# A change to a kernel

A Trainium2 kernel in raw Bass. Each change is traced through the code before it is run; then its result is given, and at the end why.

## The inputs

From the reference program:

~~~python
D_MODEL = 1024
BATCH = 1
SEQ = 512
DEPTH = 1
D_RNN = 1280
N_RNN_BLOCKS = 10
RNN_BLOCK = D_RNN // N_RNN_BLOCKS
RNN_CONV_WIDTH = 4
LRU_C = 8.0
N_HEADS = 8
HEAD_DIM = 128
D_ATTN = N_HEADS * HEAD_DIM
Q_BLOCK = 128
D_FF = 3 * D_MODEL
FFN_CONV_WIDTH = 3
RMS_EPS = 1e-6
SPLIT_SIZES = (D_RNN, D_RNN, D_ATTN, D_ATTN, D_ATTN, N_HEADS, 2 * D_MODEL)
D_IN = sum(SPLIT_SIZES)
N_MOD = 6
kernel_name = "hybrid_rglru_fox_convffn_adaln"
_drawn_inputs = setup_inputs
def setup_inputs(seed: int = 0) -> dict:
    key = jax.random.key(seed)
    ks = iter(jax.random.split(key, 40))
    nrm = lambda shape, s: jax.random.normal(next(ks), shape, jnp.float32) * s
    L = DEPTH
    a0 = jax.random.uniform(next(ks), (L, D_RNN), jnp.float32, 0.9, 0.999)
    return {
        "x": nrm((BATCH, SEQ, D_MODEL), 1.0),
        "c": nrm((BATCH, D_MODEL), 1.0),
        "w_ada": nrm((L, D_MODEL, N_MOD * D_MODEL), D_MODEL ** -0.5),
        "b_ada": nrm((L, N_MOD * D_MODEL), 0.01),
        "g_norm1": 1.0 + nrm((L, D_MODEL), 0.02),
        "w_in": nrm((L, D_MODEL, D_IN), D_MODEL ** -0.5),
        "w_rnn_conv": nrm((L, RNN_CONV_WIDTH, D_RNN), RNN_CONV_WIDTH ** -0.5),
        "b_rnn_conv": nrm((L, D_RNN), 0.01),
        "w_lru_a": nrm((L, N_RNN_BLOCKS, RNN_BLOCK, RNN_BLOCK), RNN_BLOCK ** -0.5),
        "b_lru_a": nrm((L, D_RNN), 0.01),
        "w_lru_i": nrm((L, N_RNN_BLOCKS, RNN_BLOCK, RNN_BLOCK), RNN_BLOCK ** -0.5),
        "b_lru_i": nrm((L, D_RNN), 0.01),
        "lru_lambda": jnp.log(a0) - jnp.log1p(-a0),
        "b_fgate": 3.0 + nrm((L, N_HEADS), 0.1),
        "w_proj_rnn": nrm((L, D_RNN, D_MODEL), D_RNN ** -0.5),
        "w_proj_attn": nrm((L, D_ATTN, D_MODEL), D_ATTN ** -0.5),
        "w_out": nrm((L, D_MODEL, D_MODEL), D_MODEL ** -0.5),
        "g_norm2": 1.0 + nrm((L, D_MODEL), 0.02),
        "w_ffn_up": nrm((L, D_MODEL, 2 * D_FF), D_MODEL ** -0.5),
        "w_ffn_conv": nrm((L, FFN_CONV_WIDTH, D_FF), FFN_CONV_WIDTH ** -0.5),
        "b_ffn_conv": nrm((L, D_FF), 0.01),
        "w_ffn_down": nrm((L, D_FF, D_MODEL), D_FF ** -0.5),
        "w_ada_final": nrm((D_MODEL, 2 * D_MODEL), D_MODEL ** -0.5),
        "b_ada_final": nrm((2 * D_MODEL,), 0.01),
        "g_final": 1.0 + nrm((D_MODEL,), 0.02),
    }
def setup_inputs(seed=0):
    import zlib
    import numpy as np
    out = dict(_drawn_inputs(seed))
    spreads = {}
    factors = {'b_ada': 3.691,
     'g_norm1': 5.088,
     'b_rnn_conv': 8.0,
     'b_lru_a': 35.389,
     'b_lru_i': 31.582,
     'b_fgate': 64.0,
     'g_norm2': 4.952,
     'b_ffn_conv': 37.322,
     'b_ada_final': 5.46,
     'g_final': 9.714}
    for name, (base, spread) in spreads.items():
        noise = np.random.default_rng([zlib.crc32(name.encode()), seed]).standard_normal(out[name].shape)
        drawn = base * np.exp(spread * noise) if base else spread * noise
        out[name] = __import__('jax').numpy.asarray(drawn.astype(out[name].dtype))
    for name, factor in factors.items():
        out[name] = (out[name] * factor).astype(out[name].dtype)
    return out
~~~

## The kernel

This version passes the check below. Parts that the changes do not touch are left out, as marked.

~~~python
import concourse.bass as bass
from concourse import mybir
from contextlib import ExitStack
FP32 = mybir.dt.float32
F32R = mybir.dt.float32r
BF16 = mybir.dt.bfloat16
ACT = mybir.ActivationFunctionType
ALU = mybir.AluOpType
AX_X = mybir.AxisListType.X
ds = bass.ds
P = 128
T = 512
NB = T // P
D = 1024
KD = D // P
DR = 1280
NR = DR // P
H = 8
DFF = 3 * D
NF = DFF // P
EPS = 1e-6
LRU_C = 8.0
MASKED = -1e30
RING = 2
# ... lines 25 to 28 left out
COL_FL = COL_Q + 3 * D
COL_MR = COL_FL + H
COL_MA = COL_MR + D
C_RNN = 0
C_MIX = C_RNN + NR
# ... lines 34 to 40 stand in the diff
V_BADA = 0
V_G1 = V_BADA + 5 * KD
V_CW = V_G1 + KD
V_ROWS_A = V_CW + 4 * NR
V_CB = V_ROWS_A
V_BA, V_BI, V_LAM = V_CB + NR, V_CB + 2 * NR, V_CB + 3 * NR
V_G2 = V_LAM + NR
V_ROWS_B = V_G2 + KD
V_FW = V_ROWS_B
V_FB = V_FW + 3 * NF
V_END = V_FB + NF
M_SH1, M_SC1, M_GT1, M_SH2, M_SC2 = (KD * v for v in range(5))
N_COLS, N_START = 10, 4
def hybrid_block(nc, x, c, w_ada, b_ada, g_norm1, w_in, w_rnn_conv, b_rnn_conv, w_lru_a, b_lru_a,
# ... lines 55 to 58 left out
    with ctx:
        def sem(name):
            return ctx.enter_context(nc.semaphore(name))
# ... lines 62 to 64 left out
        def at(name, kb, shape, dtype=FP32):
            return nc.alloc_sbuf_tensor_at(name, shape, dtype, offset=base + int(kb * KB))
        HI, LO = 0, 1
        h = at("h", 0, [P, 2, KD, T], F32R)
        wsplit = at("wsplit", 32, [P, RING, 2, 2048], F32R)
        wraw = at("wraw", 64, [P, RING, 2048])
# ... lines 71 to 77 stand in the diff
        yatt = at("yatt", 112, [P, 2, H, T], F32R)
        x1_nat = at("x1_nat", 128, [P, NB, D])
# ... lines 80 to 94 left out
        ada_diag = at("ada_diag", 178, [P, T])
# ... lines 96 to 100 left out
        ada2_diag = at("ada2_diag", 106, [P, T])
        ada2_diag_last = at("ada2_diag_last", 124, [P, T])
        ada2_split = at("ada2_split", 108, [P, 2, T], F32R)
        ada2_raw = [at("ada2_raw0", 120, [P, 4, T]), at("ada2_raw1", 136, [P, 4, T])]
        pt = at("pt", 160, [P, 2, 1280], F32R)
        vh = at("vh", 170, [P, 2, NB, 2 * P], F32R)
# ... lines 107 to 116 stand in the diff
        wraw_x = at("wraw_x", 80, [P, 2, 2048])
        wsplit_x = at("wsplit_x", 0, [P, 2, 2, 2048], F32R)
        act_x = at("act_x", 144, [P, 4, 2, T], F32R)
        bc = at("bc", 178, [P, 3, D])
        g_rows = at("g_rows", 190, [P, D])
# ... lines 122 to 128 left out
        ident = at("ident", 200, [P, P])
        ones = at("ones", 200.5, [P, P])
        identb = at("identb", 201, [P, P], BF16)
        maskb = at("maskb", 201.25, [P, P], BF16)
        vec = at("vec", 201.5, [P, V_END])
        mod = at("mod", 203, [P, 5 * KD])
# ... lines 135 to 139 left out
        def cols(a, n):
            return small[:, a:a + n]
        cact, csig, ccol = cols(0, KD), cols(8, KD), cols(152, KD)
# ... lines 143 to 160 stand in the diff
        w_adf_v = w_ada_final.rearrange("(k p) n -> p k n", p=P)
        w_pr_v = w_proj_rnn[0].rearrange("(k p) n -> p k n", p=P)
        w_pa_v = w_proj_attn[0].rearrange("(k p) n -> p k n", p=P)
        w_out_v = w_out[0].rearrange("(k p) n -> p k n", p=P)
# ... lines 165 to 168 left out
        x_v = x[0].rearrange("(b p) d -> p b d", p=P)
# ... lines 170 to 174 left out
        w_loaded = [sem(f"w_loaded{s}") for s in range(RING)]
        c_loaded = sem("c_loaded")
# ... lines 177 to 184 stand in the diff
        out_stored = sem("out_stored")
        w_hi = sem("w_hi")
        w_lo = sem("w_lo")
        w_used = sem("w_used")
        tile0 = sem("tile0")
# ... lines 190 to 205 left out
        xT_copied = sem("xT_copied")
        gs_done = sem("gs_done")
# ... lines 208 to 212 left out
        ada_mm = sem("ada_mm")
        ada_pick = sem("ada_pick")
        ada_sum = sem("ada_sum")
        ada_out = sem("ada_out")
# ... lines 217 to 257 left out
        mb_mul = sem("mb_mul")
        mb_add = sem("mb_add")
# ... lines 260 to 276 stand in the diff
        fconv0 = sem("fconv0")
        fconv_tap = sem("fconv_tap")
        fgelu = sem("fgelu")
        act_done = sem("act_done")
# ... lines 281 to 297 left out
        def landed(c0, i=0, stride=2):
            return 16 * (c0 // 2 + 1) + 8 * stride * i
# ... lines 300 to 306 stand in the diff
        S_AT = [(2, 0), (4, 0), (2, P), (3, 0)]
        S_ORDER = (0, 2, 3, 1)
# ... lines 309 to 311 left out
        PT_AT = {0: (5, 0, 0), 1: (6, 0, 4 * P), 3: (6, 3 * P, 7 * P), 2: (4, 2 * P, 8 * P)}
        SCALE = float(P) ** -0.5
# ... lines 314 to 317 left out
        def _(sp):
            def load(c0, i, src, k, n, stride=2):
                s = c0 % 2
                sp.wait_ge(w_lo, c0 + 1 + stride * i)
                sp.dma_start(wraw[:, s, 0:k * n].rearrange("p (k n) -> p k n", k=k), src)\
                  .then_inc(w_loaded[s], 16)
            def load_ada(idx, src, raw=(ada_raw[:, 0], ada_raw[:, 1])):
# ... lines 325 to 332 stand in the diff
                if n >= 6:
                    sp.wait_ge(ada_mm, 1)
                sp.dma_start(ada_first[:, n % 6],
                             cols_of(w_ada_v, T * (n // 2), T)[:, 4 * (n % 2):4 * (n % 2) + 4, :])\
# ... lines 337 to 341 left out
            for b in range(NB):
                sp.dma_start(x_nat[:, b], x_v[:, b]).then_inc(x_loaded[b], 16)
# ... lines 344 to 366 left out
            def load_nF(i4):
                row = nF_dram.rearrange("(a h) t -> a (h t)", a=1)[:, ds(i4 * (T // 2), 2 * T)]
                sp.dma_start(nFb[:, :, :].rearrange("p h t -> p (h t)"), row.broadcast_to([P, 2 * T]))\
                  .then_inc(nF_loaded, 16)
            load(C_ATT, 0, cols_of(w_in_v, COL_Q, 256), KD, 256)
            load(C_ATT + 1, 0, cols_of(w_in_v, COL_K, 256), KD, 256)
            load(C_ATT + 2, 0, cols_of(w_in_v, COL_V, 256), KD, 256)
            sp.wait_ge(fl_step, 6)
# ... lines 375 to 380 stand in the diff
                load_ada2(i4 // 2 + 3)
                load(C_ATT, i4, cols_of(w_in_v, COL_Q + 64 * i4, 256), KD, 256, 1)
                load(C_ATT + 1, i4, cols_of(w_in_v, COL_K + 64 * i4, 256), KD, 256, 1)
                load(C_ATT + 2, i4, cols_of(w_in_v, COL_V + 64 * i4, 256), KD, 256, 1)
                sp.wait_ge(s_add, 2 * i4)
                load_nF(i4)
            for i in range(1, H // 2):
                load_step(4 * i)
                if i < H // 2 - 1:
                    load_ada2(2 * i + 4)
# ... lines 391 to 401 stand in the diff
            load_up(0)
            for idx in range(10, 12):
                load_up(idx - 9)
                load_ada(idx, cols_of(w_ada_v, T * idx, T))
            with sp.Fori(3, 7) as i:
# ... lines 407 to 415 left out
            sp.wait_ge(act_lo, 8)
# ... lines 417 to 421 left out
            for b in range(NB):
                for half in range(2):
                    sp.wait_ge(o_done, 2 * b + half + 1)
                    cs = slice(T * half, T * half + T)
# ... lines 426 to 443 left out
        def _(ae):
            def hi(c0, i=0, n=2048, stride=2):
                s = c0 % 2
                ae.wait_ge(w_loaded[s], landed(c0, i, stride))
                ae.wait_ge(w_used, c0 + 1 + stride * i)
                ae.activation(wsplit[:, s, HI, 0:n], wraw[:, s, 0:n], ACT.Copy).then_inc(w_hi, 1)
# ... lines 450 to 467 left out
            for b in range(NB):
                ae.wait_ge(x_loaded[b], 16)
                ae.activation(sq1[:, b], x_nat[:, b], ACT.Square, accum_out=ss1[:, b:b + 1])\
                  .then_inc(ms1_sum, 1)
# ... lines 472 to 479 stand in the diff
            ae.activation(fws[:, HI].rearrange("p k h -> p (k h)"),
                          fw[:, :, :].rearrange("p k h -> p (k h)"), ACT.Copy).then_inc(fw_hi, 1)
            hi(C_RNN)
            for k in range(KD):
                ae.wait_ge(h_tmp, k + 1)
                ae.activation(h[:, HI, k], htmp[:, k % 2], ACT.Identity,
                              bias=mod[:, M_SH1 + k:M_SH1 + k + 1]).then_inc(h_hi, 1)
# ... lines 487 to 490 left out
            def conv_first(i, t):
# ... lines 492 to 497 left out
                ae.activation(xc[:, t], ps[:, t, :], ACT.Identity,
                              scale=vec[:, ds(V_CW + 3 * NR + t + 2 * i, 1)],
                              bias=vec[:, ds(V_CB + t + 2 * i, 1)]).then_inc(conv0, 1)
# ... lines 501 to 506 left out
            def gates_first(i):
                ae.wait_ge(gate_mm, 4 * i + 4)
                wait_from(ae, scan_done, 2 * i)
                for t in range(2):
                    ae.activation(ig[:, t], ps[:, 6 + t, :], ACT.Sigmoid,
                                  bias=vec[:, ds(V_BI + t + 2 * i, 1)]).then_inc(sig_done, 1)
                for t in range(2):
                    ae.activation(rg[:, t], ps[:, 4 + t, :], ACT.Sigmoid,
                                  bias=vec[:, ds(V_BA + t + 2 * i, 1)]).then_inc(sig_done, 1)
# ... lines 516 to 644 left out
            probs_hi(last, 0)
            hi(C_PRA + 1)
# ... lines 647 to 682 stand in the diff
                             (g_rows[:, :], g_final.rearrange("(a n) -> a n", a=1))):
                ae.dma_start(dst, src.broadcast_to([P, src.shape[1]])).then_inc(bc_loaded, 16)
            def down_hi(c0, i=0):
                s = c0 % 2
                ae.wait_ge(w_gated, c0 - C_DOWN + 1 + 2 * i)
                ae.wait_ge(w_used, c0 + 1 + 2 * i)
                ae.activation(wsplit[:, s, HI], wraw[:, s], ACT.Copy).then_inc(w_hi, 1)
                for u in range(2):
                    n = 2 * (c0 - C_DOWN) + u
                    ae.wait_ge(act_done, n + 1 + 4 * i)
                    ae.activation(act_s[:, 2 * (c0 % 2) + u, HI], act[:, n + 4 * i], ACT.Copy)\
                      .then_inc(act_hi, 1)
            def up_step(i, following, weights=True):
                if weights:
                    hi(C_UP + 1, i)
                for t in range(2):
                    if t == 0:
                        ae.wait_ge(tile0, first(C_UP, i))
                    else:
                        ae.wait_ge(w_used, whole(C_UP, i))
                    wait_from(ae, fgelu, 2 * i + t - 1)
                    ae.activation(cv[:, t], ps[:, t, :], ACT.Identity,
                                  scale=vec[:, ds(V_FW + 2 * NF + t + 2 * i, 1)],
                                  bias=vec[:, ds(V_FB + t + 2 * i, 1)]).then_inc(fconv0, 1)
                following(i)
                for t in range(2):
                    wait_from(ae, act_done, 2 * i + t - 1)
                    ae.wait_ge(fconv_tap, 4 * i + 2 * t + 2)
                    ae.activation(gg[:, t], cv[:, t], ACT.Gelu_apprx_tanh).then_inc(fgelu, 1)
# ... lines 712 to 736 left out
        def _(ve):
            F = FP32
            def lo(c0, i=0, n=2048, stride=2):
                s = c0 % 2
                ve.wait_ge(w_hi, c0 + 1 + stride * i)
                ve.tensor_tensor(wsplit[:, s, LO, 0:n], wraw[:, s, 0:n],
                                 wsplit[:, s, HI, 0:n].bitcast(F), ALU.subtract).then_inc(w_lo, 1)
# ... lines 744 to 766 left out
            def ada_halves(idx, acc, split):
                ve.wait_ge(ada_mm, idx)
                ve.wait_ge(ada_part, 8 * (idx - N_START) + ADA_FIRST + 8)
                ve.tensor_copy(split[:, HI], acc[:, :]).then_inc(ada_hl, 1)
# ... lines 771 to 776 left out
            def ada2(idx, k0, k1):
                ada_some(idx, k0, k1, ada2_raw, ada2_acc)
            def ada2_halves(idx):
                ada_halves(idx, ada2_acc, ada2_split)
# ... lines 781 to 798 stand in the diff
                ve.tensor_tensor(row, ps[:, 6, :], row, ALU.add).then_inc(ada_out, 1)
            newton_n = 0
            def newton(r, m):
                nonlocal newton_n
                t = newton_t[:, 0:r.shape[1]]
                for step in (lambda: ve.scalar_tensor_tensor(t, r, -0.5, r, ALU.mult, ALU.mult),
                             lambda: ve.tensor_tensor(t, t, m, ALU.mult),
                             lambda: ve.scalar_tensor_tensor(r, t, 1.5, r, ALU.add, ALU.mult)):
                    step().then_inc(newton_step, 1)
                    newton_n += 1
                    ve.wait_ge(newton_step, newton_n)
            ve.sem_inc(w_lo, RING)
# ... lines 811 to 947 left out
            for d in (13, 11, 9, 7, 5, 3, 1):
                lam_do(ve.tensor_tensor(lam_p, lam_p, lam_u, ALU.mult))
                lam_do(ve.tensor_scalar(lam_p, lam_p, 2.0 / d, None, ALU.add))
            lam_do(ve.tensor_tensor(lam_p, lam_p, lam_t, ALU.mult))
            lam_do(ve.tensor_scalar(lam_u, lam, -1.0, 0.0, ALU.mult, ALU.max))
            lam_do(ve.tensor_tensor(lam_p, lam_p, lam_u, ALU.add))
# ... lines 954 to 960 stand in the diff
            i = NR // 2 - 1
            lo(C_MIX + 1, 0, KD * P)
# ... lines 963 to 970 left out
            def gate_product(j, c0, i=0):
                ve.wait_ge(sigr_done, j + 1)
                ve.wait_ge(w_used, whole(c0, i))
# ... lines 974 to 1013 left out
            def scores_add(i, t):
                if t == 0:
                    ve.wait_ge(nF_loaded, 16 * i)
                for turn, qb in enumerate(S_ORDER):
                    n = P * (qb + 1)
                    bank, a = S_AT[qb]
# ... lines 1020 to 1032 left out
            def probs_lo(i, t):
                for g, (bank, a, n, to) in enumerate(PT_EVAC):
                    ve.wait_ge(pt_hi, 6 * (i - 1) + 3 * t + g + 1)
                    ve.tensor_tensor(pt[:, LO, to:to + n], ps[:, bank, a:a + n],
                                     pt[:, HI, to:to + n].bitcast(F), ALU.subtract).then_inc(pt_lo, 1)
            def y_lo(i, t):
                ve.wait_ge(ya_hi, 2 * (i - 1) + t + 1)
                ve.tensor_tensor(yatt[:, LO, 2 * (i - 1) + t], ps[:, 7, :],
                                 yatt[:, HI, 2 * (i - 1) + t].bitcast(F), ALU.subtract).then_inc(ya_lo, 1)
            def att_step(i, sums=True):
                a, b = 2 * i + 4, 2 * i + 5
                scores_add(i, 0)
                lo(C_ATT, i, stride=4)
# ... lines 1046 to 1052 stand in the diff
                y_lo(i, 0)
                probs_lo(i, 1)
                if sums:
# ... lines 1056 to 1062 left out
                if sums:
                    ada2(a, 7, 8)
                    ada2_halves(a)
                    ada2(b, 0, 3)
# ... lines 1067 to 1073 stand in the diff
                    ada2_halves(b)
                v_lo(i, 1)
            lo(C_ATT + 1)
# ... lines 1077 to 1082 left out
            ada2(4, 7, 8)
            ada2_halves(4)
# ... lines 1085 to 1091 stand in the diff
            v_lo(0, 1)
            with ve.Fori(1, H // 2 - 1) as i:
                att_step(i)
            att_step(H // 2 - 1, sums=False)
# ... lines 1096 to 1101 left out
            probs_lo(last, 0)
            lo(C_PRA + 1)
# ... lines 1104 to 1112 stand in the diff
                    if t == 0:
                        ve.wait_ge(tile0, first(C_PRA + cc))
                    else:
                        ve.wait_ge(w_used, whole(C_PRA + cc))
                    ve.wait_ge(siga_done, jt + 1)
                    ve.tensor_tensor(mt[:, t], ps[:, 2 * (cc % 2) + t, :], sig_a[:, jt], ALU.mult)\
                      .then_inc(mb_mul, 1)
                    ve.wait_ge(mb_mul, jt + 1)
                    ve.tensor_tensor(mt[:, t], mt[:, t], merged_a[:, jt], ALU.add).then_inc(mb_add, 1)
                for t in range(2):
                    jt = 2 * cc + t
# ... lines 1124 to 1174 stand in the diff
                w = wraw[:, s].rearrange("p (u n) -> p u n", u=2)
                ve.tensor_tensor(w, w, bc[:, 0:1].broadcast_to([P, 2, D]), ALU.mult).then_inc(w_gated, 1)
            def gate_down_x(n):
                ve.wait_ge(wx_loaded[n], 16)
                w = wraw_x[:, n].rearrange("p (u n) -> p u n", u=2)
                ve.tensor_tensor(w, w, bc[:, 0:1].broadcast_to([P, 2, D]), ALU.mult).then_inc(wx_gated, 1)
            def down_lo_x(n):
# ... lines 1182 to 1184 left out
                for u in range(2):
                    ve.wait_ge(actx_hi, 2 * n + u + 1)
                    ve.tensor_tensor(act_x[:, 2 * n + u, LO], act[:, NF - 4 + 2 * n + u],
                                     act_x[:, 2 * n + u, HI].bitcast(F), ALU.subtract).then_inc(actx_lo, 1)
# ... lines 1189 to 1196 left out
            def up_step(i, following, idx=None, weights=True):
                if weights:
                    lo(C_UP + 1, i)
                for t in range(2):
                    if t == 1 and idx is not None:
                        ada(idx)
                    ve.wait_ge(fconv0, 2 * i + t + 1)
                    for d in range(1, 3):
                        if d > 1:
                            ve.wait_ge(fconv_tap, 4 * i + 2 * t + d - 1)
                        ve.scalar_tensor_tensor(cv[:, t, d:T], ps[:, t, 0:T - d],
                                                vec[:, ds(V_FW + (2 - d) * NF + t + 2 * i, 1)],
                                                cv[:, t, d:T], ALU.mult, ALU.add).then_inc(fconv_tap, 1)
                following(i)
                for t in range(2):
                    ve.wait_ge(fgelu, 2 * i + t + 1)
                    if t == 0:
                        ve.wait_ge(tile0, first(C_UP + 1, i))
                    else:
                        ve.wait_ge(w_used, whole(C_UP + 1, i))
                    ve.tensor_tensor(act[:, 2 * i + t], gg[:, t], ps[:, 2 + t, :], ALU.mult)\
# ... lines 1218 to 1224 stand in the diff
            ve.wait_ge(ada_out, 16)
            ve.scalar_tensor_tensor(bc[:, 2], bc[:, 2], 1.0, g_rows[:, :], ALU.add, ALU.mult).then_inc(bc_done, 1)
            with ve.Fori(7, NF // 2 - 1) as i:
                up_step(i, lambda i: lo(C_UP + 2, i))
# ... lines 1229 to 1244 left out
            for b in range(NB):
                for half in range(2):
                    n, cs = 2 * b + half, slice(T * half, T * half + T)
# ... lines 1248 to 1267 left out
        def _(te):
            def mm3(dst, lhs, rhs, start, stop):
                te.matmul(dst, lhs(LO), rhs(HI), start=start, stop=False)
                te.matmul(dst, lhs(HI), rhs(LO), start=False, stop=False)
                return te.matmul(dst, lhs(HI), rhs(HI), start=False, stop=stop)
            def w_tile(s, k, t, n):
                return lambda part: wsplit[:, s, part, k * n + P * t:k * n + P * t + P]
            def features(x_, k):
                return lambda part: x_[:, part, k]
            def project(c0, x_, bank, t, n=256, kk=KD, ready=None):
                for k in range(kk):
                    if ready:
                        ready(k)
                    ins = mm3(ps[:, bank, :], w_tile(c0 % 2, k, t, n), features(x_, k), k == 0, k == kk - 1)
                return ins
            def project2(c0, x_, bank, ready):
                for k in range(KD):
                    ready(k)
                    for t in range(2):
                        ins = mm3(ps[:, bank + t, :], w_tile(c0 % 2, k, t, 256), features(x_, k),
                                  k == 0, k == KD - 1)
                        if k == KD - 1:
                            ins.then_inc(tile0 if t == 0 else w_used, 1)
# ... lines 1291 to 1303 left out
            def keep_clock(n, bank=0):
                for _ in range(n):
                    te.matmul(ps[:, bank, 0:P], ones[:, :], ident[:, :], start=True, stop=True)
# ... lines 1307 to 1492 left out
            def pra_first(k0, k1, t):
                for k in range(k0, k1):
                    te.wait_ge(ya_lo, k + 1)
                    ins = mm3(ps[:, t, :], w_tile(C_PRA % 2, k, t, 256), features(yatt, k), k == 0, k == KD - 1)
# ... lines 1497 to 1508 left out
            for t in range(2):
                pra_first(H - 1, H, t).then_inc(tile0 if t == 0 else w_used, 1)
            for cc in range(1, 4):
                te.wait_ge(w_lo, whole(C_PRA + cc))
                for t in range(2):
                    jt = 2 * cc + t
                    if cc == 1:
                        te.wait_ge(s_add, 4 * H)
# ... lines 1517 to 1569 stand in the diff
            with te.Fori(7, NF // 2) as i:
                up_step(i)
            def down_half(s, u, b, half, start, stop):
                return mm3(ps[:, 2 * b + half, :], lambda part: act_s[:, 2 * s + u, part, P * b:P * b + P],
                           lambda part: wsplit[:, s, part, D * u + T * half:D * u + T * half + T], start, stop)
            def down_chunk(c0, i=0, start=False):
                te.wait_ge(w_lo, whole(c0, i))
                te.wait_ge(act_lo, 2 * (c0 - C_DOWN) + 2 + 4 * i)
                for u in range(2):
                    for b in (2, 3, 0, 1):
                        if start and u == 0 and b == 2:
                            te.wait_ge(ada_out, 16)
                        if start and u == 0 and b == 0:
                            te.wait_ge(act_done, NF)
                        for half in range(2):
                            ins = down_half(c0 % 2, u, b, half, start and u == 0, False)
# ... lines 1586 to 1597 left out
            for b in range(NB):
                for half in range(2):
                    for u in range(2):
                        down_half((C_END - 1) % 2, u, b, half, False, False)
                    for n in range(2):
# ... lines 1603 to 1605 left out
                        for u in range(2):
                            ins = down_half_x(n, u, b, half, n == 1 and u == 1)
# ... lines 1608 to 1625 left out
~~~

## The check

Each version is built for the chip and then run in the instruction-level simulator with its race detector on. The run must end, and the outputs must be finite and agree with the reference within bounds. A version can fail by a data race, a semaphore race, a deadlock, NaN or inf, wrong values, a read of memory that it has not written, or a refusal by the build. The simulator fills memory that was never written with NaN and refuses most reads of bytes that still belong to an earlier tile.

## Change 1, to the kernel above

~~~diff
--- before.py
+++ after.py
@@ -34,7 +34,7 @@
 C_ATT = C_MIX + 2 * KD
 C_PRA = C_ATT + 4 * H // 2
 C_OUT = C_PRA + KD // 2
-C_UP = C_OUT + KD // 2
+C_UP = C_OUT + 2
 C_DOWN = C_UP + NF
 C_END = C_DOWN + NF // 2 - 2
 N_DOWN = C_END - C_DOWN
@@ -71,7 +71,8 @@
         yrnn = at("yrnn", 80, [P, 2, NR, T], F32R)
         qk = at("qk", 80, [P, 2, 2, 2, T], F32R)
         sig_a = at("sig_a", 96, [P, KD, T])
-        x1T = at("x1T", 80, [P, KD, T])
+        wsplit_o = at("wsplit_o", 80, [P, 2, 2, 2048], F32R)
+        wraw_o = at("wraw_o", 160, [P, 2, 2048])
         act = at("act", 80, [P, NF, T])
         x_nat = at("x_nat", 112, [P, NB, D])
         xT_out = at("xT_out", 80, [P, KD, T])
@@ -107,10 +108,9 @@
         prob = at("prob", 178, [P, 2, 1280])
         nFb = at("nFb", 188, [P, 2, T])
         mt = at("mt", 180, [P, 2, T])
-        sq2 = at("sq2", 178, [P, 2, T])
-        sqacc = at("sqacc", 182, [P, T])
-        diag = at("diag", 184, [P, T])
+        xn = at("xn", 178, [P, 2, D])
         htmp2 = at("htmp2", 186, [P, 2, T])
+        g1row = at("g1row", 194, [P, D])
         cv = at("cv", 144, [P, 2, T])
         gg = at("gg", 148, [P, 2, T])
         act_s = at("act_s", 160, [P, 4, 2, T], F32R)
@@ -143,18 +143,18 @@
         gs1 = cols(16, KD)
         gs2 = cols(24, KD)
         ss1, rs1 = cols(32, NB), cols(36, NB)
-        ss2, rs2 = cols(40, NB), cols(44, NB)
+        ms2, rs2 = cols(40, NB), cols(44, NB)
         ms3, rs3 = cols(48, NB), cols(52, NB)
         lam_a, lam_e, lam_t, lam_u, lam_p = (cols(56 + NR * j, NR) for j in range(5))
         sp_m8, sp_p4 = cols(106, NR), cols(116, NR)
         ss3 = cols(136, 2 * NB)
+        ss2 = cols(144, 2 * NB)
         newton_t = cols(126, NB)
         nmx = at("nmx", 205.125, [P, 2, NB])
         psum_row = at("psum_row", 205.25, [P, 2, NB])
         rsum = at("rsum", 205.375, [P, 2, NB])
         ones_r = at("ones_r", 205.5, [P, P], F32R)
         ps = ctx.enter_context(nc.psum_tensor("ps", [P, 8, T], FP32))
-        xT_dram = nc.dram_tensor("xT_dram", [P, KD, T], FP32).ap()
         nF_dram = nc.dram_tensor("nF_dram", [H, T], FP32).ap()
         w_in_v = w_in[0].rearrange("(k p) n -> p k n", p=P)
         w_ada_v = w_ada[0].rearrange("(k p) n -> p k n", p=P)
@@ -177,8 +177,9 @@
         ada_first_loaded = [sem(f"ada_first_loaded{n}") for n in range(2 * N_START)]
         ada_loaded = [sem(f"ada_loaded{s}") for s in range(2)]
         lru_loaded = sem("lru_loaded")
-        xT_stored = sem("xT_stored")
-        xT_loaded = sem("xT_loaded")
+        xr_loaded = sem("xr_loaded")
+        g1_loaded = sem("g1_loaded")
+        wo_loaded = [sem(f"wo_loaded{n}") for n in range(2)]
         nF_stored = sem("nF_stored")
         nF_loaded = sem("nF_loaded")
         bc_loaded = sem("bc_loaded")
@@ -260,17 +261,18 @@
         mb_hi = sem("mb_hi")
         mb_lo = sem("mb_lo")
         bc_done = sem("bc_done")
+        o_gated = sem("o_gated")
+        ox_gated = sem("ox_gated")
+        ox_hi = sem("ox_hi")
+        ox_lo = sem("ox_lo")
+        out_mm = sem("out_mm")
         x1_done = sem("x1_done")
-        sq_done = sem("sq_done")
-        sq_added = sem("sq_added")
-        x1n_mm = sem("x1n_mm")
-        x1n_done = sem("x1n_done")
-        ms2_mm = sem("ms2_mm")
+        ms2_sum = sem("ms2_sum")
         ms2_mean = sem("ms2_mean")
         ms2_sqrt = sem("ms2_sqrt")
         rs2_done = sem("rs2_done")
-        diag_done = sem("diag_done")
-        rs2_mm = sem("rs2_mm")
+        xn_done = sem("xn_done")
+        xn_mm = sem("xn_mm")
         h2_tmp = sem("h2_tmp")
         h2_hi = sem("h2_hi")
         h2_lo = sem("h2_lo")
@@ -300,7 +302,7 @@
         def whole(c0, i=0, stride=2):
             return c0 + RING + 1 + stride * i
         def first(c0, i=0, stride=2):
-            return c0 + 1 - (2 * KD if c0 >= C_ATT - 4 else 0) + stride * i
+            return c0 + 1 - (2 * KD if c0 >= C_ATT - 4 else 0) - (2 if c0 >= C_UP else 0) + stride * i
         def wait_from(eng, s, value):
             if not isinstance(value, int) or value > 0:
                 eng.wait_ge(s, value)
@@ -325,8 +327,9 @@
                 for s in range(2):
                     sp.wait_ge(ada_part, 8 * (idx - N_START) + ADA_FIRST + 4 * s - 4)
                     sp.dma_start(raw[s], src[:, 4 * s:4 * s + 4, :]).then_inc(ada_loaded[s], 16)
-            def load_ada2(idx):
-                load_ada(idx, cols_of(w_ada_v, T * idx, T), (ada2_raw[0][:, :, :], ada2_raw[1][:, :, :]))
+            def load_ada2(n):
+                col = 4 if n == 4 else 5 if n == N_COLS - 1 else n + 1
+                load_ada(n, cols_of(w_ada_v, T * col, T), (ada2_raw[0][:, :, :], ada2_raw[1][:, :, :]))
             def cols_of(v, col, n):
                 return v[:, :, ds(col, n)]
             def load_first(n):
@@ -375,6 +378,7 @@
             sp.dma_start(nF_dram, nF[:, :]).then_inc(nF_stored, 16)
             sp.wait_ge(nF_stored, 16)
             load_nF(0)
+            sp.dma_start(g1row[:, :], b_ada[:, 2 * D:3 * D].broadcast_to([P, D])).then_inc(g1_loaded, 16)
             load_ada2(4)
             def load_step(i4):
                 load(C_ATT - 1, i4, cols_of(w_in_v, COL_MA - 256 + 64 * i4, 256), KD, 256, 1)
@@ -391,11 +395,14 @@
             load(C_PRA - 1, 0, cols_of(w_in_v, COL_MA + 768, 256), KD, 256)
             for cc in range(4):
                 load(C_PRA + cc, 0, cols_of(w_pa_v, 256 * cc, 256), KD, 256)
+            for half in range(2):
+                load(C_OUT + half, 0, w_out_v[:, 0:4, T * half:T * half + T], 4, T)
             sp.wait_ge(pv_mm, H)
-            sp.wait_ge(xT_stored, 16)
-            sp.dma_start(x1T[:, :, :], xT_dram).then_inc(xT_loaded, 16)
-            for cc in range(4):
-                load(C_OUT + cc, 0, cols_of(w_out_v, 256 * cc, 256), KD, 256)
+            for half in range(2):
+                sp.dma_start(wraw_o[:, half].rearrange("p (k n) -> p k n", k=4),
+                             w_out_v[:, 4:8, T * half:T * half + T]).then_inc(wo_loaded[half], 16)
+            sp.wait_ge(w_used, whole(C_PRA + 3))
+            sp.dma_start(x1_nat[:, :, :], x_v).then_inc(xr_loaded, 16)
             def load_up(i):
                 load(C_UP, i, cols_of(w_up_v, 256 * i, 256), KD, 256)
                 load(C_UP + 1, i, cols_of(w_up_v, DFF + 256 * i, 256), KD, 256)
@@ -472,8 +479,6 @@
             for k in range(KD):
                 ae.wait_ge(xT_mm, k + 1)
                 ae.activation(xT_out[:, k], ps[:, 2 + k % 4, :], ACT.Copy).then_inc(xT_copied, 1)
-            ae.wait_ge(xT_copied, KD)
-            ae.dma_start(xT_dram, xT_out[:, :, :]).then_inc(xT_stored, 16)
             ae.wait_ge(ms1_mean, 1)
             ae.activation(rs1, ss1, ACT.Sqrt).then_inc(ms1_sqrt, 1)
             ae.wait_ge(small_loaded, 32)
@@ -647,36 +652,51 @@
             y_hi(last, 0)
             probs_hi(last, 1)
             y_hi(last, 1)
+            def out_hi(half):
+                ae.wait_ge(o_gated, half + 1)
+                hi(C_OUT + half)
             for cc in range(4):
-                if cc:
+                if cc == 3:
+                    out_hi(0)
+                elif cc:
                     hi(C_PRA + 1 + cc)
                 for t in range(2):
                     jt = 2 * cc + t
                     ae.wait_ge(mb_add, jt + 1)
                     ae.activation(h[:, HI, jt], mt[:, t], ACT.Copy).then_inc(mb_hi, 1)
-            def x1_rows(half):
-                for b in range(NB):
-                    ae.wait_ge(x1n_mm, 4 * half + b + 1)
-                    ae.activation(x1_nat[:, b, T * half:T * half + T], ps[:, 4 + b, :], ACT.Copy)\
-                      .then_inc(x1n_done, 1)
-            for cc in range(4):
-                hi(C_OUT + 1 + cc)
-                for t in range(2):
-                    jt = 2 * cc + t
-                    wait_from(ae, sq_added, jt - 1)
-                    ae.wait_ge(x1_done, jt + 1)
-                    ae.activation(sq2[:, t], x1T[:, jt], ACT.Square).then_inc(sq_done, 1)
-                if cc == 2:
-                    x1_rows(0)
-            ae.wait_ge(ms2_mean, 1)
-            ae.activation(rs2, ss2, ACT.Sqrt).then_inc(ms2_sqrt, 1)
+            out_hi(1)
+            for half in range(2):
+                ae.wait_ge(ox_gated, half + 1)
+                ae.activation(wsplit_o[:, half, HI], wraw_o[:, half], ACT.Copy).then_inc(ox_hi, 1)
+            hi(C_UP)
             hi(C_UP + 1)
-            for k in range(KD):
-                ae.wait_ge(h2_tmp, k + 1)
-                ae.activation(h[:, HI, k], htmp2[:, k % 2], ACT.Identity,
-                              bias=mod[:, M_SH2 + k:M_SH2 + k + 1]).then_inc(h2_hi, 1)
-            x1_rows(1)
-            ae.wait_ge(h2_lo, KD)
+            def x1_squares(b):
+                for half in range(2):
+                    n = 2 * b + half
+                    ae.wait_ge(x1_done, n + 1)
+                    ae.activation(ps[:, n, :], x1_nat[:, b, T * half:T * half + T], ACT.Square,
+                                  accum_out=ss2[:, n:n + 1]).then_inc(ms2_sum, 1)
+                ae.wait_ge(ms2_mean, 2 * b + 2)
+                ae.activation(rs2[:, b:b + 1], ms2[:, b:b + 1], ACT.Sqrt).then_inc(ms2_sqrt, 1)
+            def h2_high(b):
+                for half in range(2):
+                    n = 2 * b + half
+                    ae.wait_ge(xn_mm, n + 1)
+                    wait_from(ae, h2_lo, n - 1)
+                    for j in range(4):
+                        k = 4 * half + j
+                        ae.activation(htmp2[:, half, P * j:P * j + P], ps[:, n, P * j:P * j + P], ACT.Identity,
+                                      scale=gs2[:, k:k + 1], bias=mod[:, M_SH2 + k:M_SH2 + k + 1])\
+                          .then_inc(h2_tmp, 1)
+                    ae.wait_ge(h2_tmp, 4 * n + 4)
+                    ae.activation(h[:, HI, 4 * half:4 * half + 4, P * b:P * b + P],
+                                  htmp2[:, half].rearrange("p (k t) -> p k t", k=4), ACT.Copy).then_inc(h2_hi, 1)
+            x1_squares(0)
+            for b in range(1, NB):
+                x1_squares(b)
+                h2_high(b - 1)
+            h2_high(NB - 1)
+            ae.wait_ge(h2_lo, 2 * NB)
             for dst, src in ((bc[:, 0], b_ada[:, 5 * D:6 * D]),
                              (bc[:, 1:3].rearrange("p v d -> p (v d)"),
                               b_ada_final.rearrange("(a n) -> a n", a=1)),
@@ -781,18 +801,24 @@
             def ada_first_sums(acc, quarters, before):
                 ada_sums(acc, [(4 * (q % 2) + k, (ada_first_loaded[q], 16) if k == 0 else None, ada_first[:, q % 6, k])
                                for q in quarters for k in range(4)], before)
-            def ada_store(idx, bank=6, picked=ada_diag):
-                ve.wait_ge(ada_mm, idx + 1)
+            def ada_store(n, bank=6, picked=ada_diag, col=None):
+                picks = n + 1 if col is None else n
+                col = n if col is None else col
+                ve.wait_ge(ada_mm, n + 1)
                 ve.tensor_tensor(picked[:, :].rearrange("p (j n) -> p j n", j=4),
                                  ps[:, bank, :].rearrange("p (j n) -> p j n", j=4),
                                  ident[:, :].rearrange("p (a n) -> p a n", a=1).broadcast_to([P, 4, P]),
                                  ALU.mult).then_inc(ada_pick, 1)
-                ve.wait_ge(ada_pick, idx + 1)
-                m = mod[:, ds(4 * idx, 4)]
+                ve.wait_ge(ada_pick, picks)
+                m = mod[:, ds(4 * col, 4)]
                 ve.tensor_reduce(m, picked[:, :].rearrange("p (j n) -> p j n", j=4), AX_X, ALU.add)\
                   .then_inc(ada_sum, 1)
-                ve.wait_ge(ada_sum, idx + 1)
-                ve.tensor_tensor(m, m, vec[:, ds(V_BADA + 4 * idx, 4)], ALU.add).then_inc(ada_out, 1)
+                ve.wait_ge(ada_sum, picks)
+                ve.tensor_tensor(m, m, vec[:, ds(V_BADA + 4 * col, 4)], ALU.add).then_inc(ada_out, 1)
+            def gate1_store(n, half):
+                ve.wait_ge(ada_mm, n + 1)
+                row = g1row[:, T * half:T * half + T]
+                ve.tensor_tensor(row, ps[:, 7, :], row, ALU.add).then_inc(ada_out, 1)
             def ada_store_row(idx):
                 ve.wait_ge(ada_mm, idx + 1)
                 row = bc[:, :, :].rearrange("p v d -> p (v d)")[:, ds(T * idx - T * N_COLS, T)]
@@ -954,7 +980,6 @@
             lam_do(ve.tensor_scalar(sp_m8, lam_p, -LRU_C, None, ALU.mult))
             lam_do(ve.tensor_scalar(sp_p4, lam_p, LRU_C / 2, None, ALU.mult))
             assert n == LAM_STEPS
-            ve.wait_ge(xT_stored, 16)
             ve.wait_ge(h_tmp, KD)
             with ve.Fori(1, NR // 2) as i:
                 rnn_step(i)
@@ -1046,7 +1071,10 @@
                 probs_norm(i, 0)
                 scores_add(i, 1)
                 probs_norm(i, 1)
-                ada_store(a - 1, 7, ada2_diag if sums else ada2_diag_last)
+                if sums:
+                    ada_store(a - 1, 7, ada2_diag, a)
+                else:
+                    gate1_store(a - 1, 1)
                 probs_lo(i, 0)
                 lo(C_ATT + 1, i, stride=4)
                 qk_lo(i, 0, 0)
@@ -1067,7 +1095,7 @@
                 qk_lo(i, 1, 1)
                 lo(C_ATT + 3, i, stride=4)
                 if sums:
-                    ada_store(a, 7, ada2_diag)
+                    ada_store(a, 7, ada2_diag, a + 1)
                 v_lo(i, 0)
                 if sums:
                     ada2(b, 3, 8)
@@ -1085,7 +1113,8 @@
             ada2(5, 0, 3)
             qk_lo(0, 1, 1)
             lo(C_ATT + 3)
-            ada_store(4, 7, ada2_diag)
+            ve.wait_ge(g1_loaded, 16)
+            gate1_store(4, 0)
             v_lo(0, 0)
             ada2(5, 3, 8)
             ada2_halves(5)
@@ -1104,9 +1133,28 @@
             y_lo(last, 0)
             probs_lo(last, 1)
             y_lo(last, 1)
+            def gate_out(half):
+                ve.wait_ge(w_loaded[half], landed(C_OUT + half))
+                w = wraw[:, half].rearrange("p (k n) -> p k n", k=4)
+                row = g1row[:, T * half:T * half + T].rearrange("p (a n) -> p a n", a=1)
+                ve.tensor_tensor(w, w, row.broadcast_to([P, 4, T]), ALU.mult).then_inc(o_gated, 1)
+            def gate_out_x(half):
+                ve.wait_ge(wo_loaded[half], 16)
+                w = wraw_o[:, half].rearrange("p (k n) -> p k n", k=4)
+                row = g1row[:, T * half:T * half + T].rearrange("p (a n) -> p a n", a=1)
+                ve.tensor_tensor(w, w, row.broadcast_to([P, 4, T]), ALU.mult).then_inc(ox_gated, 1)
+            def out_lo_x(half):
+                ve.wait_ge(ox_hi, half + 1)
+                ve.tensor_tensor(wsplit_o[:, half, LO], wraw_o[:, half], wsplit_o[:, half, HI].bitcast(F),
+                                 ALU.subtract).then_inc(ox_lo, 1)
             for cc in range(4):
                 if cc:
                     lo(C_PRA + 1 + cc)
+                if cc == 2:
+                    ve.wait_ge(ada_out, N_COLS)
+                    gate_out(0)
+                if cc == 3:
+                    gate_out(1)
                 for t in range(2):
                     jt = 2 * cc + t
                     wait_from(ve, mb_lo, jt - 1)
@@ -1124,51 +1172,54 @@
                     ve.wait_ge(mb_hi, jt + 1)
                     ve.tensor_tensor(h[:, LO, jt], mt[:, t], h[:, HI, jt].bitcast(F), ALU.subtract)\
                       .then_inc(mb_lo, 1)
-            ve.wait_ge(ada_out, 10)
             ve.scalar_tensor_tensor(gs2, mod[:, M_SC2:M_SC2 + KD], 1.0, vec[:, V_G2:V_G2 + KD],
                                     ALU.add, ALU.mult).then_inc(gs_done, 1)
-            ve.wait_ge(xT_loaded, 16)
-            for cc in range(4):
-                lo(C_OUT + 1 + cc)
-                for t in range(2):
-                    jt = 2 * cc + t
-                    if t == 0:
-                        ve.wait_ge(tile0, first(C_OUT + cc))
-                    else:
-                        ve.wait_ge(w_used, whole(C_OUT + cc))
-                    ve.scalar_tensor_tensor(x1T[:, jt], ps[:, 2 * (cc % 2) + t, :],
-                                            mod[:, M_GT1 + jt:M_GT1 + jt + 1], x1T[:, jt],
-                                            ALU.mult, ALU.add).then_inc(x1_done, 1)
-                for t in range(2):
-                    jt = 2 * cc + t
-                    ve.wait_ge(sq_done, jt + 1)
-                    if jt == 0:
-                        ve.tensor_copy(sqacc[:, :], sq2[:, 0]).then_inc(sq_added, 1)
-                    else:
-                        ve.wait_ge(sq_added, jt)
-                        ve.tensor_tensor(sqacc[:, :], sqacc[:, :], sq2[:, t], ALU.add).then_inc(sq_added, 1)
-            ve.wait_ge(ms2_mm, 1)
-            ve.tensor_scalar(ss2, ps[:, 2, 0:NB], 1.0 / D, EPS, ALU.mult, ALU.add).then_inc(ms2_mean, 1)
-            ve.wait_ge(ms2_sqrt, 1)
-            ve.reciprocal(rs2, rs2).then_inc(rs2_done, 1)
-            ve.wait_ge(rs2_done, 1)
-            newton(rs2, ss2)
-            for b in range(NB):
-                ve.tensor_scalar(diag[:, P * b:P * b + P], ident[:, :], rs2[:, b:b + 1], None, ALU.mult)\
-                  .then_inc(diag_done, 1)
-            ve.wait_ge(rs2_mm, 1)
-            ve.wait_ge(gs_done, 2)
-            def h2_low(k):
-                ve.wait_ge(h2_hi, k + 1)
-                ve.scalar_tensor_tensor(h[:, LO, k], htmp2[:, k % 2], mod[:, M_SH2 + k:M_SH2 + k + 1],
-                                        h[:, HI, k].bitcast(F), ALU.add, ALU.subtract).then_inc(h2_lo, 1)
-            for k in range(KD):
-                wait_from(ve, h2_lo, k - 1)
-                ve.scalar_tensor_tensor(htmp2[:, k % 2], x1T[:, k], gs2[:, k:k + 1], ps[:, 3, :],
-                                        ALU.mult, ALU.mult).then_inc(h2_tmp, 1)
-                if k:
-                    h2_low(k - 1)
-            h2_low(KD - 1)
+            gate_out_x(0)
+            lo(C_OUT + 1)
+            gate_out_x(1)
+            out_lo_x(0)
+            out_lo_x(1)
+            lo(C_UP)
+            lo(C_UP + 1)
+            def x1_block(b):
+                for half in range(2):
+                    n, cs = 2 * b + half, slice(T * half, T * half + T)
+                    ve.wait_ge(out_mm, n + 1)
+                    ve.tensor_tensor(x1_nat[:, b, cs], ps[:, n, :], x1_nat[:, b, cs], ALU.add).then_inc(x1_done, 1)
+            def rs2_block(b):
+                ve.wait_ge(ms2_sum, 2 * b + 2)
+                ve.tensor_tensor(ms2[:, b:b + 1], ss2[:, 2 * b:2 * b + 1], ss2[:, 2 * b + 1:2 * b + 2], ALU.add)\
+                  .then_inc(ms2_mean, 1)
+                ve.wait_ge(ms2_mean, 2 * b + 1)
+                ve.tensor_scalar(ms2[:, b:b + 1], ms2[:, b:b + 1], 1.0 / D, EPS, ALU.mult, ALU.add)\
+                  .then_inc(ms2_mean, 1)
+                ve.wait_ge(ms2_sqrt, b + 1)
+                ve.reciprocal(rs2[:, b:b + 1], rs2[:, b:b + 1]).then_inc(rs2_done, 1)
+                ve.wait_ge(rs2_done, b + 1)
+                newton(rs2[:, b:b + 1], ms2[:, b:b + 1])
+                wait_from(ve, xn_mm, 2 * b - 2)
+                for half in range(2):
+                    cs = slice(T * half, T * half + T)
+                    ve.tensor_scalar(xn[:, b % 2, cs], x1_nat[:, b, cs], rs2[:, b:b + 1], None, ALU.mult)\
+                      .then_inc(xn_done, 1)
+            def h2_low(b):
+                for half in range(2):
+                    n = 2 * b + half
+                    ve.wait_ge(h2_hi, n + 1)
+                    ve.tensor_tensor(h[:, LO, 4 * half:4 * half + 4, P * b:P * b + P],
+                                     htmp2[:, half].rearrange("p (k t) -> p k t", k=4),
+                                     h[:, HI, 4 * half:4 * half + 4, P * b:P * b + P].bitcast(F), ALU.subtract)\
+                      .then_inc(h2_lo, 1)
+            ve.wait_ge(xr_loaded, 16)
+            x1_block(0)
+            rs2_block(0)
+            for b in range(1, NB):
+                x1_block(b)
+                if b > 1:
+                    h2_low(b - 2)
+                rs2_block(b)
+            h2_low(NB - 2)
+            h2_low(NB - 1)
             def gate_down(c0, i=0):
                 s = c0 % 2
                 ve.wait_ge(w_loaded[s], landed(c0, i))
@@ -1218,7 +1269,7 @@
                       .then_inc(act_done, 1)
                 if idx is not None:
                     ada_store_row(idx)
-            up_step(0, lambda i: lo(C_UP + 2, i))
+            up_step(0, lambda i: lo(C_UP + 2, i), weights=False)
             ve.wait_ge(bc_loaded, 48)
             with ve.Fori(1, 7) as i:
                 up_step(i, lambda i: lo(C_UP + 2, i), 9 + i)
@@ -1517,53 +1568,66 @@
                     else:
                         te.wait_ge(mb_mul, jt - 3)
                     project(C_PRA + cc, yatt, 2 * (cc % 2) + t, t).then_inc(tile0 if t == 0 else w_used, 1)
-            def x1_transposes(half, blocks=range(NB)):
-                for b in blocks:
+            def out_chunk(half):
+                te.wait_ge(w_lo, whole(C_OUT + half))
+                for b in (2, 3, 0, 1):
+                    if b < 2:
+                        te.wait_ge(mb_mul, 2 * b + half + 5)
+                    for k in range(4):
+                        if b == 2 and half == 0:
+                            te.wait_ge(mb_lo, k + 1)
+                        ins = mm3(ps[:, 2 * b + half, :], lambda part: h[:, part, k, P * b:P * b + P],
+                                  lambda part: wsplit[:, half, part, T * k:T * k + T], k == 0, False)
+                ins.then_inc(w_used, 1)
+            def out_block(b):
+                for half in range(2):
+                    te.wait_ge(ox_lo, half + 1)
+                    for k in range(4, KD):
+                        ins = mm3(ps[:, 2 * b + half, :], lambda part: h[:, part, k, P * b:P * b + P],
+                                  lambda part: wsplit_o[:, half, part, T * (k - 4):T * (k - 4) + T],
+                                  False, k == KD - 1)
+                    ins.then_inc(out_mm, 1)
+            def xn_transposes(b):
+                for half in range(2):
+                    te.wait_ge(xn_done, 2 * b + half + 1)
                     for j in range(4):
-                        ins = te.transpose(ps[:, 4 + b, P * j:P * j + P], x1T[:, 4 * half + j, P * b:P * b + P],
+                        k = 4 * half + j
+                        ins = te.transpose(ps[:, 2 * b + half, P * j:P * j + P], xn[:, b % 2, P * k:P * k + P],
                                            ident[:, :])
-                    ins.then_inc(x1n_mm, 1)
-            for cc in range(4):
-                te.wait_ge(w_lo, whole(C_OUT + cc))
-                for t in range(2):
-                    jt = 2 * cc + t
-                    bank = 2 * (cc % 2) + t
-                    if cc < 2:
-                        te.wait_ge(mb_mul, 5 + jt)
-                    else:
-                        te.wait_ge(x1_done, jt - 3)
-                    project(C_OUT + cc, h, bank, t, ready=(lambda k: te.wait_ge(mb_lo, k + 1)) if jt == 0 else None)\
-                        .then_inc(tile0 if t == 0 else w_used, 1)
-                    if jt == 4:
-                        te.wait_ge(x1_done, 4)
-                        x1_transposes(0)
-            te.wait_ge(x1n_done, NB)
-            te.wait_ge(x1_done, KD)
-            x1_transposes(1, (0, 1))
-            te.wait_ge(sq_added, KD)
-            for b in range(NB):
-                ins = te.matmul(ps[:, 2, b:b + 1], sqacc[:, P * b:P * b + P], ones[:, 0:1], start=True, stop=True)
-            ins.then_inc(ms2_mm, 1)
-            x1_transposes(1, (2,))
-            keep_clock(8)
-            te.wait_ge(diag_done, NB)
-            te.matmul(ps[:, 3, :], ones[:, :], diag[:, :], start=True, stop=True).then_inc(rs2_mm, 1)
-            x1_transposes(1, (3,))
-            keep_clock(8)
-            def up_step(i, peeled=False):
+                    ins.then_inc(xn_mm, 1)
+            out_chunk(0)
+            out_chunk(1)
+            te.wait_ge(mb_lo, KD)
+            out_block(0)
+            for b in range(1, NB):
+                out_block(b)
+                xn_transposes(b - 1)
+            def up_step(i):
                 te.wait_ge(w_lo, whole(C_UP, i))
-                if peeled:
-                    project2(C_UP, h, 0, lambda k: te.wait_ge(h2_lo, k + 1))
-                else:
-                    te.wait_ge(fconv_tap, 4 * i)
-                    project(C_UP, h, 0, 0).then_inc(tile0, 1)
-                    project(C_UP, h, 1, 1).then_inc(w_used, 1)
+                te.wait_ge(fconv_tap, 4 * i)
+                project(C_UP, h, 0, 0).then_inc(tile0, 1)
+                project(C_UP, h, 1, 1).then_inc(w_used, 1)
                 te.wait_ge(w_lo, whole(C_UP + 1, i))
-                wait_from(te, act_done, 2 * i)
+                te.wait_ge(act_done, 2 * i)
                 project(C_UP + 1, h, 2, 0).then_inc(tile0, 1)
                 project(C_UP + 1, h, 3, 1).then_inc(w_used, 1)
-            up_step(0, peeled=True)
-            te.wait_ge(x1n_done, 2 * NB)
+            def up_half(c0, bank, t, a):
+                for k in range(KD):
+                    ins = mm3(ps[:, bank, a:a + 256], w_tile(c0 % 2, k, t, 256),
+                              lambda part: h[:, part, k, a:a + 256], k == 0, k == KD - 1)
+                return ins
+            te.wait_ge(w_lo, whole(C_UP))
+            te.wait_ge(h2_lo, 4)
+            for t in range(2):
+                up_half(C_UP, t, t, 0)
+            xn_transposes(NB - 1)
+            te.wait_ge(w_lo, whole(C_UP + 1))
+            for t in range(2):
+                up_half(C_UP + 1, 2 + t, t, 0)
+            te.wait_ge(h2_lo, 2 * NB)
+            for c0, bank in ((C_UP, 0), (C_UP + 1, 2)):
+                for t in range(2):
+                    up_half(c0, bank + t, t, 256).then_inc(tile0 if t == 0 else w_used, 1)
             with te.Fori(1, 7) as i:
                 up_step(i)
                 ada_total(9 + i)
~~~

### Trace

1. The diff in order.
- `C_UP = C_OUT + 2`: ring chunk numbering.
- Buffers: `x1T`, `sq2`, `sqacc`, `diag` go. `wsplit_o` (80–112), `wraw_o` (160–176), `xn` (178–186), `g1row` (194–198) come. `ms2`/`ss2` columns move, and `xT_dram` goes.
- Semaphores are replaced, a net gain of three.
- `first` subtracts 2 from `C_UP` on.
- `load_ada2` permutes columns; a `g1row` load is added.
- SP loads `C_OUT` in two halves, then `wraw_o` and `x1_nat`.
- ScalarE loses the `xT_dram` store and gains `out_hi`, `x1_squares`, `h2_high`.
- VectorE: `ada_store` gets `col`; `gate1_store`, `gate_out`, `gate_out_x`, `x1_block`, `rs2_block`, `h2_low` come; `up_step(0)` uses `weights=False`.
- TensorE: `out_chunk`, `out_block`, `xn_transposes`, `up_half`.

2. Ring numbers. C_MIX=10, C_ATT=26, C_PRA=42, C_OUT=46, C_UP=48. C_OUT is even, so `half` equals the slot. `out_chunk` increments `w_used` once per chunk, giving `whole(46)`=49 and `whole(47)`=50. `hi(48)` waits for `w_used` 49, which is chunk 46 finished. Chunks 46 and 47 give no `tile0`; after C_PRA the count is 46−16=30, and `first(48)` = 48+1−16−2 = 31, the next increment. The counts agree.

3. Does the permuted ada order keep its counts? On SP the loop is a Python `range`, so `n` is an int: 4,5,6,7,8,9 go to columns 4,6,7,8,9,5. On VectorE, `ada_store(a - 1, 7, ada2_diag, a)` at i=1 is n=5, col 6; then n=6, col 7; i=2 gives 7→8 and 8→9. `gate1_store(4, 0)` and `gate1_store(9, 1)` take columns 4 and 5. `ada_pick` holds 4 after the start, so n=5 is its fifth increment and `picks`=5; n=8 gives 8. `ada_out` is 4+1+4+1=10=`N_COLS`. TensorE's guard on bank 7 is in left-out lines; `ada_out` keeps its old count, `ada_pick` and `ada_sum` end two lower.

4. `g1row`: who writes it first? The DMA loads the gate bias, `ve.wait_ge(g1_loaded, 16)` precedes `gate1_store(4, 0)`, and each store adds bank 7's row. The old diagonal pick shows that every partition holds the total. `ve.wait_ge(ada_out, N_COLS)` stands before `gate_out(0)`. The left-out allocations may share 194–198; nothing printed does.

5. Can the halves of w_out deadlock? `load(46)` waits for `w_lo` 47, met by `lo(44)` at cc=1; `load(47)` by `lo(45)` at cc=2. VectorE at cc=2 then runs `gate_out(0)`. ScalarE at cc=3 runs `out_hi(0)`: `o_gated` 1, and `w_used` 47 from chunk 44. VectorE at cc=3 runs `lo(46)`, then `gate_out(1)`. ScalarE's `out_hi(1)` needs chunk 45, which TensorE finishes. VectorE goes `gate_out_x(0)`, `lo(47)`, `gate_out_x(1)`, `out_lo_x`; ScalarE goes `out_hi(1)`, `ox_hi` twice, `hi(48)`, `hi(49)`. `hi(49)` needs chunk 47, which needs `lo(47)`. No cycle.

6. Overlaps. `wraw_o` lies over `pt` (160–170) and `vh` (170–178); `sp.wait_ge(pv_mm, H)` orders it. `wsplit_o` lies over `qk` and `sig_a`. ScalarE writes it after `ox_gated`, which VectorE gives after waiting for `mb_mul` 8, the last `sig_a` read. `x1_nat` (128–144) lies over `yatt` LO; SP waits for `whole(C_PRA + 3)`, the last `yatt` matmul. `xn` covers `mt`, whose last reads are `mb_hi` and `mb_lo`, before x1. `bc` over `xn` and `htmp2` waits for `h2_lo` 8. `act` over `wsplit_o` is written after `tile0` for `C_UP + 1`, behind every `out_block`.

7. The removed `xT_stored` wait guarded `xT_out` against `yrnn` at 80. The store that it awaited is gone, and `ve.wait_ge(h_tmp, KD)` remains for the VectorE reads.

8. PSUM in the output projection. Bank 2b+half; for b=0,1, `mb_mul` ≥ n+5 is exactly the evacuation of jt=4+n. Banks 6 and 7 follow `ya_lo` 8 in `pra_first`; bank 4's scores follow `s_add` 4H. Each bank holds one open group: start at k=0, stop at k=7 in `out_block`. `mb_lo` 1..4 cover k 0..3, and `mb_lo` 8 precedes k 4..7.

9. The block pipeline. b=0: `out_mm` 1,2 → `x1_done` 1,2 → ScalarE squares into the same bank, already read → `ms2_sum` 2 → `ms2_mean` 1,2 → `ms2_sqrt` 1 → Newton → `xn_done` 1,2. TensorE has issued `out_block(1)` and then transposes 0. b=2: `x1_block(2)` needs `out_mm` 6, after transposes 0; `h2_low(0)` needs `h2_hi` 2, which ScalarE gives after `x1_squares(1)`, already satisfied by `rs2_block(1)`. b=3: `h2_low(1)` needs `h2_hi` 4; ScalarE reaches `h2_high(1)` after `ms2_sqrt` 3. Last: TensorE waits for `h2_lo` 4, given before `rs2_block(3)`, so transposes 3 follow `xn_done` 8, and `h2_lo` reaches 8. No circle.

10. Slot reuse. `xn[b % 2]` waits for `xn_mm` 2b−2, the transposes of block b−2. `htmp2[half]` at n waits for `h2_lo` n−1, the use at n−2. `h2_high(b)` overwrites token block b of `h` while `out_block` reads later blocks only.

11. The dropped `gs_done` wait: may ScalarE read `gs2` too early? `scale=gs2[:, k:k + 1]` comes after `xn_mm`, which follows `xn_done` from a VectorE instruction many places behind the `gs2` write. The Trainium skill's Vector engine page says that the next operation starts after the pipe empties, but warns that this makes no same-engine read-after-write safe. Here the reader is another engine, behind a completion increment of a much later operation, with several completed VectorE round trips between. `mod` is covered by the `ada_out` 10 wait.

12. `up_half` restarts a bank for columns 256–511 after columns 0–255. The Trainium skill's PSUM page says that a first matmul clears bits over the bank, not data, so the finished half stays. Banks 0–3 were evacuated by `h2_lo` 4, and bank 6 for the later ada totals by `h2_lo` 8. `tile0` and `w_used` come twice each, in the order of chunks 48 and 49.

13. `lo(C_UP + 1)` moved before x1, matching `weights=False`; `hi(C_UP + 1)` was already peeled on ScalarE. Operands: ScalarE writes fp32 into PSUM, and each VectorE operation has at most one PSUM input.

14. No printed line gives a failure. The riskiest new access is the overwrite of `h` by block during the output projection, closed by the chain `out_mm`, `x1_done`, `xn_done`, `xn_mm`. What remains is the left-out guard on bank 7 and the left-out neighbours of `g1row`. The forecast is a pass.

Verdict before the run: it passes the check (chance of passing: 79 in 100).

### Result

The version passed the check. It also gave the right result on a Trainium2 chip.

## Why change 1 passed

A near version failed with a data race:

~~~text
RaceCondition: Single-core race (core 0)
READ(wraw_51) without proper synchronization with prior op WRITE(wraw_51) that updates w_loaded1 to 416, but this READ only waited on w_loaded1 >= 400. The prior op is SDMA packets on HWDGE queue of SP (qSPDynamicHW) engines 0,1,2,3,4,5,6,7,8,9,10,11,12,13,14,15 (#95 on engine 0).
Prior Instruction I-309 :  SP DMACopy wait:S[w_lo]>=52 out=[dt.float32@wraw_51_set+2048:[[4096, 128], [256, 8], [1, 256]]] in=[dt.float32@in_w_ffn_up_set+3328:[[6144, 128], [786432, 8], [1, 256]]] queue=qSPDynamicHW mode=Copy oob_is_err=True cce_op=AluOpType.bypass single_packet=False ant_dge_precooked=True  update:S[w_loaded1]+=16
[cut]
~~~

From that version to this one:

~~~diff
--- before.py
+++ after.py
@@ -803,4 +803,5 @@
                                for q in quarters for k in range(4)], before)
             def ada_store(n, bank=6, picked=ada_diag, col=None):
+                picks = n + 1 if col is None else n
                 col = n if col is None else col
                 ve.wait_ge(ada_mm, n + 1)
@@ -809,9 +810,9 @@
                                  ident[:, :].rearrange("p (a n) -> p a n", a=1).broadcast_to([P, 4, P]),
                                  ALU.mult).then_inc(ada_pick, 1)
-                ve.wait_ge(ada_pick, n + 1 if col is n else n)
+                ve.wait_ge(ada_pick, picks)
                 m = mod[:, ds(4 * col, 4)]
                 ve.tensor_reduce(m, picked[:, :].rearrange("p (j n) -> p j n", j=4), AX_X, ALU.add)\
                   .then_inc(ada_sum, 1)
-                ve.wait_ge(ada_sum, n + 1 if col is n else n)
+                ve.wait_ge(ada_sum, picks)
                 ve.tensor_tensor(m, m, vec[:, ds(V_BADA + 4 * col, 4)], ALU.add).then_inc(ada_out, 1)
             def gate1_store(n, half):
@@ -1269,5 +1270,5 @@
                 if idx is not None:
                     ada_store_row(idx)
-            up_step(0, lambda i: lo(C_UP + 2, i))
+            up_step(0, lambda i: lo(C_UP + 2, i), weights=False)
             ve.wait_ge(bc_loaded, 48)
             with ve.Fori(1, 7) as i:
~~~

The easiest place to break was the split of ring chunk `C_UP + 1` (49, slot 1). The change moves `lo(C_UP + 1)` ahead of x1, so the call in VectorE's `up_step(0)` must not run it again. `weights=False` does that.

In the near version `weights` stayed at its default `True`, so `lo(49)` ran twice. The code gives the count: `ve.sem_inc(w_lo, RING)` plus chunks 0 to 49 make `w_lo` 52 after the first run. That is what `load(C_UP + 1, 1, ...)` waits for (49 + 1 + 2). The message shows that load: `S[w_lo]>=52`, source offset 3328 = 3072 + 256, taking `w_loaded1` to 416. The second `lo` waits only on `w_hi` 50, long since met, whose producer `hi(49)` waited for `landed(49)` = 400. So it reads `wraw` slot 1 while the next weights land. The message does not name the reader, so this pairing is likely; 400 against 416 and slot 1 fit it.

The second run would also put `w_lo` one ahead for later waits (not run separately). The rule comes from the code: `w_lo` frees the slot, so each chunk must be split exactly once. The `picks` edits compute the same values and do not matter. The chip run gave the right result.

The trace in hindsight. Step 13 decided it, but in one clause: "matching `weights=False`". It did not count what a second `lo(49)` would do: `w_lo` 52 would already have freed the slot, and 53 would run ahead. The last step named another access, the overwrite of `h`, as riskiest. Recounted and right: the chunk numbers and `first(48)` = 31 (step 2), `picks` 5 to 8 and `ada_out` 10 (step 3), the `w_lo` waits 47 and 48 (step 5), and the block pipeline (step 9). Steps 3 and 4 left open the TensorE guard on bank 7 and the neighbours of `g1row`; both rest on left-out lines, and the pass shows no failure there in these runs. ScalarE's call of `up_step(0)` is left out too.

To carry over. When a ring chunk's split is hoisted out of a loop helper, check that the helper's first call skips it. Count the release semaphore to see which load a second run would meet.
